# A change to a kernel

A Trainium2 kernel in Tile. Each change is traced through the code before it is run; then its result is given, and at the end why.

## The inputs

From the reference program:

~~~python
D_MODEL = 1024
BATCH = 1
SEQ = 256
DEPTH = 2
GRID_W = 64
CTX_LEN = 256
D_MIX = D_MODEL
F_GROUPS = 4
F_GROUP_DIM = 64
F_WIDTH = F_GROUPS * F_GROUP_DIM
MLA_HEADS = 8
QK_NOPE_DIM = 64
QK_ROPE_DIM = 32
V_HEAD_DIM = 64
MLA_WIDTH = MLA_HEADS * V_HEAD_DIM
Q_LORA_RANK = 256
KV_LORA_RANK = 128
CONV_WIDTH = D_MIX - F_WIDTH - MLA_WIDTH
CONV_KERNEL = 31
D_IN = F_WIDTH + Q_LORA_RANK + KV_LORA_RANK + QK_ROPE_DIM + 2 * CONV_WIDTH
SPLITS = (F_WIDTH,
          F_WIDTH + Q_LORA_RANK,
          F_WIDTH + Q_LORA_RANK + KV_LORA_RANK,
          F_WIDTH + Q_LORA_RANK + KV_LORA_RANK + QK_ROPE_DIM)
D_FF = 4 * D_MODEL
N_MOD = 6
ROPE_BASE = 10000.0
ROPE_AXIS_DIM = QK_ROPE_DIM // 2
ATTN_SCALE = (QK_NOPE_DIM + QK_ROPE_DIM) ** -0.5
Q_BLOCK = 128
EPS = 1e-6
DEPTH_2 = 1
N_BRANCH = 3
MIX_W = D_MODEL // 2
RWKV_HEAD = 64
RWKV_HEADS = MIX_W // RWKV_HEAD
RWKV_DECAY_RANK = 64
RWKV_A_RANK = 64
RWKV_G_RANK = 128
RWKV_GN_EPS = RWKV_HEAD * 1e-5
S5_GROUP = 16
def setup_inputs(seed=0):
    out = dict(first_inputs(seed))
    for name, value in second_inputs(seed + 1).items():
        if name != "x":
            out[name + "_2"] = value
    return out
def setup_inputs(seed=0):
    import zlib
    import numpy as np
    out = dict(_drawn_inputs(seed))
    spreads = {}
    factors = {'norm1_g': 3.886,
     'q_norm_g': 8.0,
     'kv_norm_g': 8.0,
     'b_dw': 8.0,
     'conv_ln_g': 4.95,
     'conv_ln_b': 8.0,
     'norm_mix_2': 3.165,
     'rw_w_up_2': 2.75,
     'rw_a0_2': 5.663,
     'rw_k_k_2': 64.0,
     'rw_k_a_2': 7.025,
     'rw_ln_w_2': 37.313,
     'rw_ln_b_2': 41.993,
     's5_a_re_2': 64.0,
     's5_a_im_2': 38.024,
     's5_b_re_2': 52.368,
     's5_b_im_2': 54.104,
     's5_c_re_2': 54.04,
     's5_c_im_2': 52.2,
     's5_log_step_2': 42.744,
     's5_b_glu_2': 64.0,
     'gla_norm_2': 7.646,
     'norm_mem_2': 8.0,
     'norm_xattn_2': 8.0,
     'norm_ffn_2': 17.091,
     'ffn_conv_b_2': 17.455,
     'norm_final_2': 7.968}
    for name, (base, spread) in spreads.items():
        noise = np.random.default_rng([zlib.crc32(name.encode()), seed]).standard_normal(out[name].shape)
        drawn = base * np.exp(spread * noise) if base else spread * noise
        out[name] = __import__('jax').numpy.asarray(drawn.astype(out[name].dtype))
    for name, factor in factors.items():
        out[name] = (out[name] * factor).astype(out[name].dtype)
    return out
~~~

## The kernel

This version passes the check below. Parts that the changes do not touch are left out, as marked.

~~~python
from contextlib import ExitStack, contextmanager
from types import SimpleNamespace
import numpy as np
import concourse.bacc as bacc
import concourse.bass as bass
import concourse.tile as tile
from concourse import mybir
from concourse.bass_utils import run_bass_kernel_spmd
F32 = mybir.dt.float32
F32R = mybir.dt.float32r
U32 = mybir.dt.uint32
AF = mybir.ActivationFunctionType
ALU = mybir.AluOpType
AX = mybir.AxisListType
PSUM = bass.MemoryType.PSUM
P = 128
T = 256
# ... lines 18 to 54 left out
    row = (n // 64).astype(np.float32)
# ... lines 56 to 86 left out
        at = 0
# ... lines 88 to 115 left out
    off, at = {}, 0
# ... lines 117 to 200 left out
        self.core, self.key, self.engine = core, key, engine
# ... lines 202 to 209 left out
        self.core, self.pool, self.bufs, self.slots = core, pool, bufs, {}
    def tile(self, shape, dt, tag=None, bufs=None, **kw):
        if tag is not None:
            kw.update(tag=tag, bufs=bufs or self.bufs)
        t = self.pool.tile(shape, dt, **kw)
        if tag is not None:
            used = self.core.used
            slots = self.slots.setdefault(tag, [])
            if len(slots) == kw["bufs"]:
                old = min(slots, key=lambda n: used.get(n, 0.0))
                slots.remove(old)
                used[t.name] = used.get(old, 0.0)
            slots.append(t.name)
        return t
# ... lines 224 to 231 left out
        self.columns = {}
# ... lines 233 to 241 left out
        row = ap.ap[0][0] or 1
# ... lines 243 to 290 left out
        at = max(self.clock[key], ready)
# ... lines 292 to 300 left out
        for ap, write in ops:
# ... lines 302 to 314 left out
        for ap, write in ops:
# ... lines 316 to 345 left out
    def sums(self, ones="ones"):
        g = self.g
        ps = g.psum("ax")
# ... lines 349 to 351 left out
class Early:
# ... lines 353 to 367 left out
    def shifts(self, blocks, pss):
# ... lines 369 to 371 left out
        V = g.nc.vector
# ... lines 373 to 377 left out
        sh = g.sm.tile([P, KD, 2, 2], F32R, tag="sh", bufs=1, name=g.nm("sh"))
        g.split(self.shift.rearrange("p i k -> p k i"), sh[:, :, 0], sh[:, :, 1])
        ps = g.psum("ax")
        for i, b in enumerate(blocks):
            for k, (wh, wl) in enumerate(b):
                g.nc.tensor.matmul(ps[:, 4 * i:4 * i + 4], wh, sh[:, k].rearrange("p q i -> p (q i)"), start=k == 0, stop=False,
                                   skip_group_check=True)
                g.nc.tensor.matmul(ps[:, 4 * i:4 * i + 2], wl, sh[:, k, 0], start=False, stop=k == KD - 1,
                                   skip_group_check=True)
# ... lines 387 to 398 left out
class Prog:
# ... lines 400 to 405 left out
        self.cp = pool
# ... lines 407 to 420 left out
    def c(self, name):
        p, o, n = C_OFF[name]
        return self.cst[p][:, o:o + n]
    def later(self, tile, after):
        self.nc.vector.tensor_copy(tile[:, 0:1], after[:, 0:1])
    def load_cst(self, part, pool, after=None):
# ... lines 427 to 450 left out
        if self.dump_to is not None and name in self.dump_to:
            self.nc.sync.dma_start(self.a[name], ap)
    def psum(self, tag="mm"):
        return self.ps.tile([P, 512], F32, tag=tag, bufs=self.nbanks[tag], name=self.nm(tag))
# ... lines 455 to 474 left out
        per = 1024 // wide
        per = per // kt * kt if kt <= per else (kt + 1) // 2 if wide == P else per
# ... lines 477 to 501 left out
        mm = self.nc.tensor.matmul
        mm(out, lh, rh, start=start, stop=False, **kw)
        mm(out, lh, rl, start=False, stop=False, **kw)
        mm(out, ll, rh, start=False, stop=stop, **kw)
# ... lines 506 to 509 left out
        at = 0
# ... lines 511 to 561 left out
        for _ in self.stream(jobs):
            pass
    def warm(self, after=None):
        t = self.sm.tile([P, 1], F32, tag="warm", bufs=1, name=self.nm("warm"))
        self.nc.scalar.activation(t, self.eps(4) if after is None else after, AF.Abs_reciprocal_sqrt, bias=self.eps(4))
# ... lines 567 to 603 left out
        for at in range(24):
# ... lines 605 to 629 left out
        for _ in range(n):
# ... lines 631 to 637 left out
    def scale1(self, mod, at, k=slice(None)):
# ... lines 639 to 646 left out
    def norm_mod(self, sq, mod, shift, streams, out, slot, early=None):
# ... lines 648 to 654 left out
        for k in range(KD):
            hi, lo = slot()
            t = self.tmp(n)
            if late:
                self.scale1(mod, shift + 1, slice(k, k + 1))
            for i in streams:
                s = slice(i * T, i * T + T)
                sh = mod[:, i, 8 * shift + k:8 * shift + k + 1]
                self.stt(t[:, s], self.x[k][:, s], s1[:, i, k:k + 1], r[:, s])
                nc.scalar.activation(hi[:, s], t[:, s], AF.Identity, bias=sh)
                self.stt(lo[:, s], t[:, s], sh, hi[:, s].bitcast(F32), ALU.add, ALU.subtract)
            out.append((hi, lo))
            yield
    def resid(self, mod, gate, streams, sq=None, early=None):
        def evac(m, ps):
            for i in streams:
                s = slice(i * T, i * T + T)
# ... lines 672 to 689 left out
    def memory(self):
# ... lines 691 to 693 left out
        ms = [self.tmp(T, "mem") for _ in range(KD)]
# ... lines 695 to 708 left out
        def keep(dst, ps):
            t = self.tmp(ps.shape[1], "kv")
            nc.scalar.copy(t, ps)
            nc.sync.dma_start(dst, t)
        def values():
            ps = [None]
            for ci in range(8):
                def load(ci=ci):
                    return self.wsplit(a["wv"][ci], 4, 1024, T)
                def run(wb, ci=ci):
                    if ci % 2 == 0:
                        ps[0] = self.psum("ax")
                    for k in range(4):
                        hi, lo = mn[4 * (ci % 2) + k]
                        for tau in range(2):
                            s = slice(tau * P, tau * P + P)
                            self.mm3(ps[0][:, tau * T:tau * T + T], hi[:, s], lo[:, s], *wb(k, 0), ci % 2 == k == tau == 0,
                                     ci % 2 == 1 and k == 3, skip_group_check=True)
# ... lines 727 to 730 left out
        def jobs():
            self.mark("mem.k")
            yield from self.jobs(a["wk"], KD, P, mn, T, lambda m, ps: keep(self.kd[:, m], ps[:, :T]), tag="ax")
# ... lines 734 to 749 left out
    def transposed(self, p, n):
        pt = self.psum("ax")
        for o in range(0, n, P):
            self.nc.tensor.transpose(pt[:, o:o + P], p[:, o:o + P], self.c("ident"))
        return pt
    @staticmethod
    def pipeline(n, stages, wait=lambda t: []):
# ... lines 757 to 761 left out
    def layer(self, l, sq):
        with self.banks(f"m{l}", mm=2, sc=2, ax=3), self.pool(f"tm{l}") as tp:
# ... lines 764 to 767 left out
        with ExitStack() as es:
            es.enter_context(self.banks(f"f{l}", mm=5, ax=2))
# ... lines 770 to 777 left out
    def mixer(self, l, sq):
# ... lines 779 to 786 left out
        names = ("u0", "u1", "ckv", "cq", "zf", "kv", "q")
# ... lines 788 to 803 left out
        def ev_in(m, ps):
# ... lines 805 to 813 left out
            elif k == "ckv":
                nc.scalar.copy(ckv, ps)
# ... lines 816 to 819 left out
            elif k[0] == "c":
                nc.scalar.copy(cq[j][:, :n], ps[:, :n])
                E["cq"].done = j == 1
            else:
                nc.scalar.copy(zf[j][:, :n], ps[:, :n])
# ... lines 825 to 833 left out
        def values_keys():
# ... lines 835 to 846 left out
            for tt in range(4):
                ps = self.psum()
                s = slice(tt * P, tt * P + P)
                self.mm3(ps, ckvn[0][:, s], ckvn[1][:, s], *wv, True, True)
                v = self.tmp(512, "v")
                nc.scalar.copy(v, ps)
# ... lines 853 to 870 left out
        def small(name, rhs, at):
            w = self.tm.tp.tile([P, 512], F32, tag=name, name=self.nm(name), bufs=1)
            self.later(w, zf[1])
            nc.sync.dma_start(w, a[f"{name}{l}"][0])
            yield
            for m in range(2):
                ps = self.psum("ax")
# ... lines 878 to 883 left out
        def fourier():
# ... lines 885 to 890 left out
            for tt in range(n // P):
                ps = self.psum("ax")
# ... lines 893 to 896 left out
                nc.scalar.copy(t, ps)
                ab.append(t)
                yield []
            for j in range(2):
                ps = self.psum("ax")
# ... lines 902 to 910 left out
                nc.scalar.copy(yf[j][:, :n], ps[:, :n])
                yield
            yield from end
        def conv():
# ... lines 915 to 930 left out
            ps = self.psum("ax")
# ... lines 932 to 947 left out
        def proj(pr):
            if pr % 2 == 0:
                pair_w["q"] = self.wsplit(a[f"w_uq{l}"][pr // 2], 2, 1024)
            wq = pair_w["q"]
            for e in range(2):
                hd = 2 * pr + e
# ... lines 954 to 961 left out
            self.mm3(ps, *wkv[0](0, pr), ckvn[0], ckvn[1], True, True)
            for e in range(2):
                kt_ = kts[2 * (pr % 2) + e]
                self.split(ps[64 * e:64 * e + 64, :], kt_[0:64, 0, :], kt_[0:64, 1, :])
        units = [(pr, si, qt, e) for pr in range(4) for si in streams for qt in range(2) for e in range(2)]
        per = len(units) // 4
        st = [{} for _ in units]
        def scores(t):
            pr, si, qt, e = units[t]
            if t % per == per - 3 and pr < 3:
                proj(pr + 1)
            q, kk = qs[2 * pr + e], kts[2 * (pr % 2) + e]
            k0 = 0 if si == 0 else 2
            nk = (4 - k0) * P
            f = slice(si * T + qt * P, si * T + qt * P + P)
# ... lines 977 to 982 left out
        def turn(t):
# ... lines 984 to 986 left out
            nc.scalar.copy(st[t]["pt"][:, :nk], pts[:, :nk])
        def values(t):
            pr, si, qt, e = units[t]
            if e == 0:
                return
            if t % per == 1:
                po[pr] = self.psum()
            k0, nk, f = (st[t][q] for q in ("k0", "nk", "f"))
            for kt in range(nk // P):
                for e in range(2):
                    hd = 2 * pr + e
                    nc.tensor.matmul(po[pr][64 * e:64 * e + 64, f], vt[k0 + kt][:, hd * 64:hd * 64 + 64],
                                     st[t - 1 + e]["pt"][:, kt * P:kt * P + P], start=kt == 0,
                                     stop=kt == nk // P - 1, tile_position=(0, 64 * e))
            if t % per == per - 1:
                cat[2 + pr] = slot()
                self.split(po[pr][:, :n], *cat[2 + pr])
        def attention():
# ... lines 1005 to 1007 left out
            for _ in range(4):
# ... lines 1009 to 1044 left out
        if l:
            for _ in filler.gen:
                pass
        for k in range(8):
            self.dump(f"cat{l}_{k}", cat[k][0].bitcast(F32))
# ... lines 1050 to 1063 left out
    def mlp(self, l, sq):
# ... lines 1065 to 1095 left out
        for _ in self.norm_mod(sq, mod, 3, streams, h, slot, self.early):
            next(first)
        self.mark(f"L{l}.mlp")
        for _ in first:
# ... lines 1100 to 1107 left out
        for qd in range(4):
            if qd < 3:
                for _ in up(qd + 1):
# ... lines 1111 to 1118 left out
        for k in range(8):
            self.dump(f"xl{l}_{k}", self.x[k])
        return sq
    def block1(self):
# ... lines 1123 to 1126 left out
        with ExitStack() as es:
# ... lines 1128 to 1136 left out
            cc = self.v("cc").rearrange("p (k i) -> p k i", i=2)
            self.cs = self.c1.tile([P, KD, 32], F32, name="cs")
            nc.vector.memset(self.cs, 0.0)
            nc.scalar.activation(self.cs[:, :, 0:2], cc, AF.Silu)
# ... lines 1141 to 1162 left out
        ps = sq.sums()
# ... lines 1164 to 1219 left out
    def halves(i):
        return slice(64 * (i % 2), 64 * (i % 2) + 64)
    def rwkv_in(self, h, done):
        nc = self.nc
        cp = self.rw
        mu = self.v("rw_mu")
        self.mark("rw.in")
        prs = [cp.tile([P, 2, T], F32, name=f"rw_in{q}") for q in range(7)]
        sh = [prs[i // 2][:, i % 2, :] for i in range(14)]
        def ev(m, ps):
            i = (12, 4, 5, 6, 7, 0, 1, 2, 3, 8, 9, 10, 11, 13)[m]
            t = sh[i]
# ... lines 1232 to 1235 left out
        self.rw_sh = prs, sh
        yield from self.jobs(self.a["w2_rw"], KD, P, h, T, ev, lead=2, early=self.early, lead2=1)
    def rwkv(self, out, ins):
        wa_, k_, r_, v_, all_ = ins
        yield wa_
        prs, sh = self.rw_sh
        nc = self.nc
        V = nc.vector
        mm = nc.tensor.matmul
        a = self.a
        cp = self.rw
        A3 = "p (c t) -> p c t"
        H3 = "p (h t) -> p h t"
        hp = cc_ = self.halves
        self.mark("rw.prep")
        r, k, v, wa, gd = sh[0:4], sh[4:8], sh[8:12], sh[12], sh[13]
        flat = [t.rearrange("p e t -> p (e t)") for t in prs]
        quads = [cp.tile([P, 1024], F32, name=f"rw_m{q}") for q in range(6)]
        tiles = [t[:, e * 512:e * 512 + 512] for t in quads for e in range(2)]
        half = [t[:, e * T:e * T + T] for t in tiles for e in range(2)]
        Tk = [cp.tile([P, 2, 512], F32, name=f"rw_tok{q}") for q in range(3)]
        Bt, Kt, Vt = Tk
        wup = Bt[:, 0, :]
        nc.sync.dma_start(wup, a["rw_up"])
        nc.scalar.activation(wa[0:64, :], wa[0:64, :], AF.Tanh)
        E = Kt.rearrange("p a b -> p (a b)")
        dec = cp.tile([P, 4, 4], F32, name="rw_dec")
        sig, av = half[0:4], half[4:8]
        for j in range(4):
            s = slice(j * P, j * P + P)
            pw = self.psum("ax")
            mm(pw[:, :T], wup[0:64, s], wa[0:64, :], start=True, stop=True)
            nc.scalar.activation(sig[j], pw[:, :T], AF.Sigmoid, bias=self.v("rw_w0")[:, j:j + 1])
            pq = self.psum("ax")
            mm(pq[:, :T], wup[64:128, s], wa[64:128, :], start=True, stop=True)
            nc.scalar.activation(av[j], pq[:, :T], AF.Sigmoid, bias=self.v("rw_a0")[:, j:j + 1])
            yield
        def tokens(q, src):
            for tau in range(2):
                pt = self.psum("ax")
                for j in range(4):
                    nc.tensor.transpose(pt[:, j * P:j * P + P], src[j][:, tau * P:tau * P + P], self.c("ident"))
                nc.scalar.copy(Tk[q][:, tau, :], pt)
        kkc = self.v("rw_k_k")
        yield k_
        cs, en, sq, rs = (half[8 + 4 * i:12 + 4 * i] for i in range(4))
        for j in range(4):
            V.tensor_tensor_scan(cs[j], self.c("scanm"), sig[j], 0.0, op0=ALU.mult, op1=ALU.add)
            nc.scalar.activation(sq[j], k[j], AF.Square, scale=kkc[:, j:j + 1])
        yield
        for p in range(2):
            pn = self.psum("ax")
            for j in range(2):
                mm(pn[:, j * T:j * T + T], self.c("blk"), sq[2 * p + j], start=True, stop=True)
            nc.scalar.activation(tiles[10 + p], pn, AF.Ln, bias=self.eps(1))
        yield []
        nc.scalar.activation(quads[5], quads[5], AF.Exp, scale=-0.5)
        for t in (quads[3], E):
            self.later(t, quads[5])
# ... lines 1295 to 1301 stand in the diff
            e_ = E[:, j * T:j * T + T].rearrange(A3, t=64)
            kac = self.v("rw_k_a")[:, j:j + 1]
            self.stt(rs[j], k[j], kkc[:, j:j + 1], rs[j])
            V.tensor_mul(sq[j], rs[j], av[j])
            V.tensor_scalar(av[j], av[j], kac, self.ka1[:, j:j + 1], op0=ALU.mult, op1=ALU.add)
            V.tensor_mul(av[j], k[j], av[j])
            V.tensor_mul(K[j], av[j], en[j])
            V.tensor_copy(AR[j][:, :, 0, 0], rs[j].rearrange(A3, t=64)[:, :, 0])
            V.tensor_mul(AR[j][:, :, 0, 1:64], rs[j].rearrange(A3, t=64)[:, :, 1:64], e_[:, :, 0:63])
            V.tensor_mul(AR[j][:, :, 1, :], r[j].rearrange(A3, t=64), e_)
            self.stt(av[j], r[j], self.v("rw_r_k")[:, j:j + 1], av[j])
            V.tensor_mul(B[j], sq[j], en[j])
            yield
        tokens(0, B)
        tokens(1, K)
        yield v_
        tokens(2, v)
        for p in range(2):
            pb = self.psum("ax")
            for j in range(2):
                mm(pb[:, j * T:j * T + T], self.c("blk"), av[2 * p + j], start=True, stop=True)
            V.tensor_mul(flat[4 + p], pb, flat[4 + p])
        yield all_
        nc.scalar.activation(gd, gd, AF.Sigmoid)
        yield self.ins
        yield []
        def bc(name, lo=0, n=8):
            return self.c(name)[:, lo:lo + 64].unsqueeze(1).to_broadcast([P, n, 64])
        self.mark("rw.mat")
        Ls, Ts, Us, MG = [], [], [], []
        for par in range(2):
            hr = slice(64 * par, 64 * par + 64)
            L = tiles[10 + par]
            pl = self.psum("ax")
            for tau in range(2):
                for j in range(4):
                    o = (4 * tau + j) * 64
                    for cc in range(2):
                        c = 2 * tau + cc
                        mm(pl[cc_(c), o:o + 64], AR[j][hr, c, 0, :], B[j][hr, c * 64:c * 64 + 64], start=True, stop=True)
            nc.scalar.copy(L, pl)
            yield []
            tms, u0 = tiles[par], tiles[2 + par]
            t3, u3 = tms.rearrange(H3, t=64), u0.rearrange(H3, t=64)
            V.tensor_mul(t3, L.rearrange(H3, t=64), bc("lv0n"))
            V.tensor_add(t3, t3, bc("eye64"))
            gm, hm, m_ = (t.rearrange(H3, t=64) for t in tiles[4 + 3 * par:7 + 3 * par])
            for src, lo, up in ((B, gm, None), (K, hm, m_)):
                for tau in range(2):
                    pp = self.psum("ax").rearrange("p (h e t) -> p h e t", h=4, e=2)
                    for j in range(4):
                        for cc in range(2):
                            c = 2 * tau + cc
                            mm(pp[cc_(c), j, :, :], src[j][hr, c * 64:c * 64 + 64], AR[j][hr, c, :, :],
                               start=True, stop=True)
                    qs = slice(4 * tau, 4 * tau + 4)
                    if up is None:
                        V.tensor_mul(u3[:, qs, :], pp[:, :, 0, :], bc("lv0tn", n=4))
                    else:
                        V.tensor_mul(up[:, qs, :], pp[:, :, 0, :], bc("up_s", n=4))
                    V.tensor_mul(lo[:, qs, :], pp[:, :, 1, :], bc("up_i", n=4))
                    yield []
            V.tensor_add(u3, u3, bc("eye64"))
            Ls.append(L)
            Ts.append(tms)
            Us.append(u0)
            MG.append((m_, gm, hm))
        def prod(lhs, rhs):
            p_ = self.psum("ax")
            for q in range(8):
                for cc in range(2):
                    f = slice(q * 64, q * 64 + 64)
                    mm(p_[cc_(cc), f], lhs[cc_(cc), f], rhs[cc_(cc), f], start=True, stop=True)
            return p_
        for l in range(5):
            ys = []
            for par in range(2):
                ll, y = flat[par], flat[2 + par]
                nc.gpsimd.tensor_mul(ll.rearrange(H3, t=64), Ls[par].rearrange(H3, t=64), bc("lv", 64 * l))
                py = prod(ll, Us[par])
                nc.scalar.copy(y, py)
                ys.append(y)
            yield [ys[0]]
            for par in range(2):
# ... lines 1386 to 1459 stand in the diff
            pm = self.psum("ax")
            mm(pm, self.c("blk"), Yp[p], start=True, stop=True)
            self.stt(Yp[p], pm, -1.0 / 64, Yp[p], ALU.mult, ALU.add)
            nc.scalar.activation(sq[p], Yp[p], AF.Square)
        yield
        for p in range(2):
            pm = self.psum("ax")
            mm(pm, self.c("blk"), sq[p], start=True, stop=True)
            nc.scalar.activation(rs[p], pm, AF.Ln, bias=self.eps(2), scale=1.0 / 64)
        nc.scalar.activation(quads[2], quads[2], AF.Exp, scale=-0.5)
        for p in range(2):
            V.tensor_mul(Yp[p], Yp[p], rs[p])
            for j in (2 * p, 2 * p + 1):
                V.tensor_scalar(Y[j], Y[j], self.v("rw_ln_w")[:, j:j + 1], self.v("rw_ln_b")[:, j:j + 1],
                                op0=ALU.mult, op1=ALU.add)
            V.tensor_add(Yp[p], Yp[p], flat[4 + p])
            V.tensor_mul(Yp[p], Yp[p], tiles[p])
        yield
        for j in range(4):
            self.dump(f"y_rw{j}", Y[j])
            out.append(Y[j])
    def columns2(self, after):
        nc = self.nc
        V = nc.vector
        pp = self.pre
        def t16(name, n=16):
            return pp.tile([P, n], F32, name="pre_" + name)
        self.mu1, self.ka1 = t16("mu1", 14), t16("ka1", 4)
        self.later(self.mu1, after)
        self.later(self.ka1, after)
        V.tensor_scalar(self.mu1, self.v("rw_mu"), -1.0, 1.0, op0=ALU.mult, op1=ALU.add)
        V.tensor_scalar(self.ka1, self.v("rw_k_a"), -1.0, 1.0, op0=ALU.mult, op1=ALU.add)
        ar, ai, ls = self.v("s5_a_re"), self.v("s5_a_im"), self.v("s5_ls")
        dt, mag, ang, k, h, sn, cs_ = (t16(n) for n in ("dt", "mag", "ang", "k", "h", "sn", "cs"))
        tmp = t16("tmp")
        self.later(dt, after)
# ... lines 1496 to 1501 left out
        V.tensor_scalar(k, k, magic, None, op0=ALU.subtract)
# ... lines 1503 to 1512 left out
        V.tensor_scalar(cs_, h, -2.0, 1.0, op0=ALU.mult, op1=ALU.add)
        nr, ni, den, fr, fi = dt, ang, k, t16("fr"), t16("fi")
        V.tensor_mul(nr, mag, cs_)
# ... lines 1516 to 1529 left out
        powers = [(cs_, sn)]
        for q in range(7):
            pr, pi = powers[-1]
            nr, ni = t16(f"pr{q + 1}"), t16(f"pi{q + 1}")
            V.tensor_mul(nr, pr, pr)
            V.tensor_mul(tmp, pi, pi)
            V.tensor_sub(nr, nr, tmp)
            self.stt(ni, pr, 2.0, pi)
            powers.append((nr, ni))
        pw = pp.tile([P, 4, 2, 16], F32, name="pre_pw")
        V.tensor_mul(pw[:, 0, 0], mag, cs_)
# ... lines 1541 to 1543 left out
        for at, q in ((1, 1), (3, 2)):
# ... lines 1545 to 1555 left out
    def s5_tables(self):
        nc = self.nc
        V = nc.vector
        m4, pw, powers, fr, fi = self.s5_pre
        cp = self.s5t
        tab = cp.tile([P, 2, 16, 64], F32, name="s5_tab")
# ... lines 1562 to 1566 left out
        frb, fib = (t.unsqueeze(2).to_broadcast([P, 16, 32]) for t in (fr, fi))
        cf = cp.tile([P, 2, 16, 32], F32, name="s5_cf")
# ... lines 1569 to 1579 left out
        for q, (pr, pi) in enumerate(powers):
            w = 1 << q
            prb = pr.unsqueeze(2).to_broadcast([P, 16, w])
            pib = pi.unsqueeze(2).to_broadcast([P, 16, w])
# ... lines 1584 to 1596 left out
    def s5(self, u, cp, ready):
        nc = self.nc
        V = nc.vector
        mm = nc.tensor.matmul
        m4, pw, tab, cf = self.s5_tab
        self.mark("s5.core")
        bw = cp.tile([P, 2, 4, P], F32, name="s5_b")
        bt = cp.tile([P, 2, 16, 32], F32, name="s5_bt")
# ... lines 1605 to 1610 left out
        m1, m2, m3, m_ = (scratch() for _ in range(4))
        zs = [scratch() for _ in range(4)]
        J4 = "p (j t) -> p j t"
        ins = [bw]
        for l in range(3):
            pps = []
            for e in range(2):
                pps.append(self.psum("fx"))
                wide = zs[2 * (l % 2) + e]
                nc.scalar.copy(wide.rearrange("p (j q c) -> p j q c", j=4, q=4),
                               pw[:, l, e].rearrange("p (q j) -> p j q", q=4).unsqueeze(3).to_broadcast([P, 4, 4, 32]))
                for jj in range(4):
                    mm(pps[e][:, jj * P:jj * P + P], wide[:, jj * P:jj * P + P], self.c("ident"), start=True, stop=True)
            yield
            t = cp.tile([P, 2, 4, P], F32, name=f"s5_in{l}")
# ... lines 1626 to 1636 left out
        d0 = cp.tile([P, 4, 64], F32, name="s5_d0")
        E4 = "p (j e t) -> p j e t"
        Z4 = "p (e j t) -> p e j t"
        for h in range(2):
            qs = (2 * h, 2 * h + 1)
            pj = [self.psum("fx") for _ in qs]
            for jj in range(4):
                for part in range(2):
                    for s in range(4):
                        for q, ps in zip(qs, pj):
                            r = slice(32 * q, 32 * q + 32)
                            for e in range(2):
                                hr = slice(64 * e, 64 * e + 64)
                                o = (2 * jj + part) * 64
                                mm(ps[hr, o:o + 64], ins[3 - s][r, part, jj, hr], u[jj][r, s * 64:s * 64 + 64],
                                   start=s == 0, stop=s == 3, tile_position=(32 * q, 64 * e))
                yield []
            for q, ps in zip(qs, pj):
                js = slice(4 * q, 4 * q + 4)
                co, si = (tab[:, e, js, :].unsqueeze(2).to_broadcast([P, 4, 2, 64]) for e in range(2))
# ... lines 1657 to 1663 left out
                V.tensor_mul(d0, self.c("scanm").rearrange(J4, t=64), m4[:, js].unsqueeze(2).to_broadcast([P, 4, 64]))
# ... lines 1665 to 1669 left out
                co, si = (tab[:, e, js, :].unsqueeze(1).to_broadcast([P, 2, 4, 64]) for e in range(2))
# ... lines 1671 to 1676 left out
        py = [self.psum("fx") for _ in range(2)]
        def to(q, jj, a, b):
            o = jj % 2 * T
            return py[jj // 2][32 * q:32 * q + 32, o + a:o + b]
        cl = cf
        other = cp.tile([P, 2, 16, 32], F32, name="s5_cl")
        for l in range(5):
            if l:
                ar, ai = (pw[:, 0, e].unsqueeze(2).to_broadcast([P, 16, 32]) for e in range(2))
# ... lines 1686 to 1694 left out
                for jj in range(4):
                    for part in range(2):
                        for q in range(4):
                            mm(to(q, jj, (l - 1) * 64 + 1, l * 64), cl[:, part, 4 * q + jj, :],
                               zs[q].rearrange(Z4, e=2, j=4)[:, part, jj, 0:63], start=False,
                               stop=l == 4 and part == 1, tile_position=(0, 32 * q), skip_group_check=True)
            if l < 4:
                pk = self.psum("ax")
# ... lines 1703 to 1707 left out
                kl = cp.tile([P, 4, 32], F32, tag="s5_k", bufs=2, name=self.nm("s5_k"))
                nc.scalar.copy(kl.rearrange("p j t -> p (j t)"), pk[:, :P])
                yield
                for jj in range(4):
                    for q in range(4):
                        r = slice(32 * q, 32 * q + 32)
                        mm(to(q, jj, l * 64, T), kl[r, jj, :], u[jj][r, 0:T - l * 64], start=l == jj % 2 == 0, stop=False,
                           tile_position=(32 * q, 32 * q), skip_group_check=True)
                yield []
        yield
        for jj in range(4):
            t = (m1, m2, m3, m_)[jj][:, :T]
            self.stt(t, u[jj], self.v("s5_d")[:, jj:jj + 1], py[jj // 2][:, jj % 2 * T:jj % 2 * T + T], ALU.mult, ALU.add)
            nc.scalar.activation(u[jj].rearrange("p (c s) -> p s c", s=4), t.rearrange("p (s c) -> p s c", s=4),
                                 AF.Gelu_apprx_tanh)
    def s5_glu(self, u, res):
        nc = self.nc
        ys = []
        for jj in range(4):
            hi, lo = self.hl(T, True)
            self.split(u[jj], hi, lo)
            ys.append((hi, lo))
# ... lines 1730 to 1737 left out
        return self.jobs(self.a["w2_glu"], 4, 256, ys, T, ev)
    def gla_in(self, h, cp, done):
# ... lines 1740 to 1742 left out
        gku = cp.tile([P, T], F32, name="gk_up")
        nc.sync.dma_start(gku, a["gk_up"])
        gkd = cp.tile([P, T], F32, name="gla_gkd")
        qk = [cp.tile([P, T], F32, name=f"gla_qk{m}") for m in range(4)]
        go = [cp.tile([P, T], F32, name=f"gla_go{m}") for m in range(4)]
        vt = [cp.tile([P, 512], F32, name=f"gla_v{tau}") for tau in range(2)]
        self.gla_t = gku, gkd, qk, go, vt
        gqk = [gkd] + qk
        yield from self.jobs(a["w2_gqk"], KD, P, h, T, lambda m, ps: nc.scalar.copy(gqk[m], ps[:, :T]))
        vps = []
        for ci in range(4):
            def load(ci=ci):
                return self.wsplit(a["w2_gv"][ci], 2, 1024, 512)
            def run(wb, ci=ci):
                if ci == 0:
                    vps.extend(self.psum() for _ in range(2))
                for k in range(2):
                    hi, lo = h[2 * ci + k]
                    for tau in range(2):
                        s = slice(tau * P, tau * P + P)
                        self.mm3(vps[tau], hi[:, s], lo[:, s], *wb(k, 0), ci == 0 and k == 0, ci == 3 and k == 1)
                if ci == 3:
                    for tau in range(2):
                        nc.scalar.copy(vt[tau], vps[tau])
# ... lines 1767 to 1772 left out
    def gla(self, cp, out, ins):
        yield ins
        nc = self.nc
        V = nc.vector
        mm = nc.tensor.matmul
        gku, gkd, qk, go, vt = self.gla_t
        hp = cc_ = self.halves
        self.mark("gla.prep")
        pz = self.psum("fx")
        for i in range(2):
            mm(pz[:, i * T:i * T + T], gku[0:16, i * P:i * P + P], gkd[0:16, :], start=True, stop=True)
        z, az = (cp.tile([P, 512], F32, name="gla_" + q) for q in ("z", "az"))
        for i in range(2):
            nc.scalar.activation(z[:, i * T:i * T + T], pz[:, i * T:i * T + T], AF.Identity,
# ... lines 1787 to 1791 left out
        cs = cp.tile([P, 2, 4, 64], F32, name="gla_cs")
# ... lines 1793 to 1795 left out
        eb = cp.tile([P, 2, 4, 64], F32, name="gla_eb")
# ... lines 1797 to 1801 left out
        for i in range(2):
            V.tensor_sub(e4[:, i], cs[:, i, :, 63:64].to_broadcast([P, 4, 64]), cs[:, i])
# ... lines 1804 to 1810 left out
        at = cp.tile([P, 2, 4, P], F32, name="gla_att")
# ... lines 1812 to 1814 left out
        for tau in range(2):
            for i in range(2):
                o = (2 * tau + i) * P
                nc.tensor.transpose(pt[:, o:o + P], kd[i][:, tau * P:tau * P + P], self.c("ident"))
        kt = cs.rearrange("p i c t -> p i (c t)")
        nc.scalar.copy(kt, pt.rearrange("p (a b) -> p a b", a=2))
        self.mark("gla.core")
        for par in range(2):
            hr = slice(64 * par, 64 * par + 64)
            pa = self.psum("fx")
            for c in range(4):
                for i in range(2):
                    o = ((c // 2) * 2 + i) * 64
                    s = slice(c * 64, c * 64 + 64)
                    mm(pa[cc_(c), o:o + 64], ki[i][hr, s], qd[i][hr, s], start=True, stop=True)
            for cc in range(2):
                r = slice(64 * cc, 64 * cc + 64)
                for tau in range(2):
                    V.copy_predicated(at[r, tau, par::2, r],
                                      self.c("up_i")[r].bitcast(U32).unsqueeze(1).to_broadcast([64, 2, 64]),
                                      pa[r, tau * P:tau * P + P].rearrange("p (i t) -> p i t", i=2))
            yield
        S = [None]
        for c in range(3):
            pu = self.psum("fx")
            tau = c // 2
            for hd in range(4):
                mm(pu[hp(hd), (hd // 2) * P:(hd // 2) * P + P], kt[cc_(c), tau, hd * 64:hd * 64 + 64],
                   vt[tau][cc_(c), hd * P:hd * P + P], start=True, stop=True)
            Sn = cp.tile([P, 4, P], F32, name=f"gla_S{c}")
            nc.gpsimd.memset(Sn, 0.0)
            for hd in range(4):
                r, i = hp(hd), hd // 2
                if c:
                    self.stt(Sn[r, hd], S[-1][r, hd], eb[r, i, c, 63:64], pu[r, i * P:i * P + P], ALU.mult, ALU.add)
                else:
                    V.tensor_copy(Sn[r, hd], pu[r, i * P:i * P + P])
            S.append(Sn)
            yield []
        for hd in range(4):
            yield
            po = self.psum("fx")
            for tau in range(2):
                mm(po[:, tau * P:tau * P + P], vt[tau][:, hd * P:hd * P + P], at[:, tau, hd, :], start=True, stop=False,
                   skip_group_check=True)
                for cc in range(2):
                    c = 2 * tau + cc
                    if c:
                        mm(po[:, c * 64:c * 64 + 64], S[c][:, hd, :], qd[hd // 2][:, c * 64:c * 64 + 64], start=False,
                           stop=cc == 1, skip_group_check=True)
            ov = self.tmp(T, "go")
            nc.scalar.copy(ov, po[:, :T])
# ... lines 1867 to 1886 left out
        V = self.nc.vector
# ... lines 1888 to 1896 left out
    def mixer2(self):
        nc = self.nc
        a = self.a
        with ExitStack() as es:
# ... lines 1901 to 1908 left out
            rin = [Chain() for _ in range(5)]
# ... lines 1910 to 1912 left out
            def inputs():
                def s5_in():
                    def ev(m, ps):
                        nc.scalar.copy(u[m].rearrange("p (s c) -> p c s", s=4),
# ... lines 1917 to 1935 left out
            cp = self.es.enter_context(self.pool("cst", side="right"))
            self.load_cst("c", cp)
            with self.pool("s5", side="right") as sp:
                def s5_():
                    yield from self.s5(u, sp, sin)
                def fill():
# ... lines 1942 to 1944 left out
                    yield from self.gates(h, 1, cp)
# ... lines 1946 to 1951 left out
                    yield from self.gates(h, 2, cp)
# ... lines 1953 to 1956 left out
                    yield from self.gates(h, 0, cp)
# ... lines 1958 to 1987 left out
    def xattn(self):
# ... lines 1989 to 1991 left out
        ms = [self.hl(T) for _ in range(KD)]
# ... lines 1993 to 2000 left out
        vt = [vt[tau::2] for tau in range(2)]
# ... lines 2002 to 2017 left out
        for _ in self.norm2(self.x2, g, sq, h, early):
            next(qs)
        self.mark("xa.q")
        for _ in qs:
# ... lines 2022 to 2025 left out
        st = [{} for _ in units]
        pt = {}
        def scores(t):
            hd, qt = units[t]
            sc = st[t]["sc"] = self.psum("sc")
            s = slice(qt * P, qt * P + P)
# ... lines 2032 to 2037 left out
        def turn(t):
            hd, qt = units[t]
            if qt == 0:
                pt[hd] = [self.hlt(T) for _ in range(2)]
            s = slice(qt * P, qt * P + P)
# ... lines 2043 to 2045 left out
        def values(t):
# ... lines 2047 to 2049 left out
            for dt in range(2):
                po = self.psum()
                for kt in range(2):
                    v = vt[kt][hd]
                    s = slice(dt * P, dt * P + P)
# ... lines 2055 to 2058 left out
        for _ in self.pipeline(len(units), ((1, probs), (0, scores), (2, turn), (3, values))):
# ... lines 2060 to 2069 left out
    def ffn(self, sq):
# ... lines 2071 to 2092 left out
        for _ in self.norm2(self.x2, self.v("norm_ffn"), sq, h, self.early):
            next(up)
        self.mark("ffn.up")
        for _ in up:
# ... lines 2097 to 2102 left out
    def block2(self):
        with ExitStack() as es:
            with self.es2, self.weights("mx", 3, 1024, 2) as self.w, self.banks("mix", mm=2, ax=4, fx=2):
# ... lines 2106 to 2108 left out
            es.enter_context(self.banks("xa", mm=3, sc=2, ax=3))
# ... lines 2110 to 2116 left out
    def load(self):
        nc = self.nc
        nc.sync.dma_start(self.vec, self.a["vec"])
        self.load_cst("a", self.cp)
# ... lines 2121 to 2158 left out
~~~

## The check

Each version is built for the chip and then run in the instruction-level simulator with its race detector on. The run must end, and the outputs must be finite and agree with the reference within bounds. A version can fail by a data race, a semaphore race, a deadlock, NaN or inf, wrong values, a read of memory that it has not written, or a refusal by the build. The simulator fills memory that was never written with NaN and refuses most reads of bytes that still belong to an earlier tile. Tile gives a tile its slot at its first write; tiles of one tag take their slots in the order in which the code first writes them, while other ready work may be reordered; a deadlock over slots is found when the kernel is built. The race detector takes semaphore waits and drains, with what follows from them, as order. Queue order serves between TensorE's matmuls and transposes, except in the row-tile case below; on another engine it does not order a compute instruction's write after an earlier compute instruction's read, whatever the distance. It also counts as data races, when nothing orders them, two engines on one PSUM bank and 32-partition quadrant, reads included; two matmuls from different row tiles of one tiling mode into one bank and quadrant; and two Pool instructions in which different Q7 cores both read or both write the same 16 partitions, the cores being counted from each operand's start partition. A wait on an engine's compute instruction covers its earlier compute instructions. Most reads of SBUF or PSUM bytes last written under another tensor's name are refused, padding included.

## Change 1, to the kernel above

~~~diff
--- before.py
+++ after.py
@@ -1295,7 +1295,8 @@
         nc.scalar.activation(quads[3], quads[2], AF.Exp, scale=DECAY)
         nc.scalar.activation(E, quads[2], AF.Exp, scale=-DECAY)
         nc.scalar.copy(dec, E.rearrange("p (j c t) -> p j c t", j=4, t=64)[:, :, :, 63])
-        AR = [cp.tile([P, 4, 2, 64], F32, name=f"rw_AR{j}") for j in range(4)]
+        ARs = cp.tile([P, 4, 4, 2, 64], F32, name="rw_AR")
+        AR = [ARs[:, j] for j in range(4)]
         yield r_
         B, K = r, k
         for j in range(4):
@@ -1386,74 +1387,113 @@
                 tms, u0, y = Ts[par], Us[par], ys[par]
                 if l < 4:
                     pt_ = prod(y, tms)
-                pu_ = prod(tms, y)
-                if l < 4:
+                    pu_ = prod(tms, y)
                     V.tensor_sub(tms, tms, pt_)
                     V.tensor_sub(u0, u0, pu_)
+                    yield [Us[0] if par else ys[1]]
                 else:
-                    V.tensor_sub(u0, pu_, u0)
-                yield [Us[0] if par else ys[1]]
+                    pt_ = prod(y, tms)
+                    V.tensor_sub(tms, pt_, tms)
+                    yield [] if par else [ys[1]]
         self.mark("rw.state")
-        Sp = [t.rearrange("p (j e t) -> p j e t", j=4, e=2) for t in tiles[10:12]]
-        for q in range(2):
-            nc.gpsimd.memset(Sp[q], 0.0)
+        At, MV = flat[0:2], flat[2:4]
+        for tau in range(2):
+            pt_ = self.psum("ax")
+            for j in range(4):
+                for cc in range(2):
+                    mm(pt_[cc_(cc), j * P:j * P + P], AR[j][:, 2 * tau + cc, 0, :], self.c("ident"), start=True, stop=True)
+            nc.scalar.copy(At[tau], pt_)
+            pv = self.psum("ax")
+            for hd in range(8):
+                f = slice(hd * 64, hd * 64 + 64)
+                for cc in range(2):
+                    mm(pv[cc_(cc), f], MG[hd % 2][0][cc_(cc), 4 * tau + hd // 2, :], Vt[cc_(cc), tau, f], start=True,
+                       stop=True)
+            nc.scalar.copy(MV[tau], pv)
+            yield []
+        UB, UG = (tiles[2], tiles[10]), (tiles[3], tiles[11])
+        yield [Ts[1]]
+        for tau in range(2):
+            for out_, rhs in ((UB, None), (UG, 1)):
+                pu_ = self.psum("ax")
+                for hd in range(8):
+                    f = slice(hd * 64, hd * 64 + 64)
+                    q = 4 * tau + hd // 2
+                    for cc in range(2):
+                        r = cc_(cc)
+                        mm(pu_[r, f], Ts[hd % 2][r, q * 64:q * 64 + 64], MG[hd % 2][rhs][r, q, :] if rhs else Bt[r, tau, f],
+                           start=True, stop=True)
+                if rhs:
+                    nc.scalar.copy(out_[tau], pu_)
+                else:
+                    V.tensor_copy(out_[tau], pu_)
+        yield [UB[0], UB[1]]
+        Rt = tiles[4].rearrange("p (c j t) -> p c j t", c=2, j=4)
+        Ss = [None] + [t.rearrange("p (j t) -> p j t", j=4) for t in (tiles[7][:, :T], tiles[7][:, T:], sh[12])]
+        pq = [self.psum("ax") for _ in range(2)]
+        pS = [pq[0][:, :T], pq[1][:, :T], pq[0][:, T:]]
+        def each(c):
+            for hd in range(8):
+                yield hp(hd), hd // 2, cc_(c), c // 2, slice(hd * 64, hd * 64 + 64)
+        def q_(c):
+            for hp_, j, r, tau, f in each(c):
+                o = pS[c][hp_, j * 64:j * 64 + 64]
+                mm(o, UB[tau][r, f], MV[tau][r, f], start=c < 2 and j == 0, stop=False, skip_group_check=True)
+                mm(o, Kt[r, tau, f], Vt[r, tau, f], start=False, stop=c == 0, skip_group_check=True)
+        q_(0)
+        V.tensor_mul(Ss[1], pS[0].rearrange("p (j t) -> p j t", j=4), dec[:, :, 0:1].to_broadcast([P, 4, 64]))
+        q_(1)
+        q_(2)
+        for c in (1, 2):
+            pr = self.psum("ax")
+            for hp_, j, r, tau, f in each(c):
+                mm(pr[hp_, j * 64:j * 64 + 64], At[tau][r, f], UB[tau][r, f], start=True, stop=True)
+            V.tensor_add(Rt[:, c - 1], pr[:, :T].rearrange("p (j t) -> p j t", j=4), bc("eye64", n=4))
+        yield [Rt]
+        def next_(c):
+            for hp_, j, r, tau, f in each(c):
+                mm(pS[c][hp_, j * 64:j * 64 + 64], Rt[hp_, c - 1, j, :], Ss[c][hp_, j, :], start=False, stop=True,
+                   skip_group_check=True)
+            V.tensor_mul(Ss[c + 1], pS[c].rearrange("p (j t) -> p j t", j=4), dec[:, :, c:c + 1].to_broadcast([P, 4, 64]))
+        next_(1)
+        yield [UG[1]]
+        for b in (1, 2, 3):
+            pz = self.psum("ax")
+            for hp_, j, r, tau, f in each(b):
+                mm(pz[hp_, j * 64:j * 64 + 64], At[tau][r, f], UG[tau][r, f], start=True, stop=True)
+            V.tensor_add(ARs[:, :, b, 1, :], ARs[:, :, b, 1, :], pz[:, :T].rearrange("p (j t) -> p j t", j=4))
+            if b == 1:
+                yield [Ss[2]]
+                next_(2)
         Y = sh[0:4]
         G = half[0:4]
-        gup = flat[0]
+        gup = tiles[4]
+        self.later(gup, Ss[3][:, 0])
         nc.sync.dma_start(gup, a["rw_gup"])
+        py = [self.psum("ax").rearrange("p (j c t) -> p j c t", j=4, c=2) for _ in range(2)]
+        for c in (0, 2, 1, 3):
+            for hp_, j, r, tau, f in each(c):
+                o = py[c % 2][hp_, j, c // 2, :]
+                mm(o, MV[tau][r, f], UG[tau][r, f], start=c < 2 and j == 0, stop=False, skip_group_check=True)
+                mm(o, Vt[r, tau, f], MG[hp_.start // 64][2][r, 4 * tau + j, :], start=False, stop=c == 0,
+                   skip_group_check=True)
+            if c == 2:
+                yield []
+        yield [Ss[3], ARs]
+        for c in (3, 1, 2):
+            for hp_, j, r, tau, f in each(c):
+                mm(py[c % 2][hp_, j, c // 2, :], Ss[c][hp_, j, :], AR[j][hp_, c, 1, :], start=False, stop=True,
+                   skip_group_check=True)
+        for p in range(2):
+            yp = flat[p].rearrange("p (j c i t) -> p j c i t", j=2, c=2, i=2)
+            nc.scalar.copy(yp[:, :, :, 0], py[0][:, 2 * p:2 * p + 2])
+            V.tensor_copy(yp[:, :, :, 1], py[1][:, 2 * p:2 * p + 2])
+        yield [gup]
         for j in range(4):
             pg = self.psum("ax")
             mm(pg[:, :T], gup[:, j * P:j * P + P], gd, start=True, stop=True)
             nc.scalar.copy(G[j], pg[:, :T])
-        for c in range(4):
-            tau, cs_ = c // 2, cc_(c)
-            S, Sn = Sp[c % 2], Sp[(c + 1) % 2]
-            px = self.psum("ax")
-            for hd in range(8):
-                o = px[cs_, hd * 64:hd * 64 + 64]
-                q = 4 * tau + hd // 2
-                if c:
-                    mm(o, AR[hd // 2][:, c, 0, :], S[:, hd // 2, hd % 2, :], start=True, stop=False)
-                mm(o, MG[hd % 2][0][cs_, q, :], Vt[cs_, tau, hd * 64:hd * 64 + 64], start=c == 0, stop=True)
-            xn, sa = flat[2], flat[3]
-            nc.scalar.copy(xn[cs_, :], px[cs_, :])
-            yield
-            pa = self.psum("ax")
-            for hd in range(8):
-                q = (4 * tau + hd // 2) * 64
-                f = slice(hd * 64, hd * 64 + 64)
-                mm(pa[cs_, f], Us[hd % 2][cs_, q:q + 64], xn[cs_, f], start=True, stop=True)
-            nc.scalar.copy(sa[cs_, :], pa[cs_, :])
-            yield
-            if c < 3:
-                pS = self.psum("ax")
-                for hd in range(8):
-                    f = slice(hd * 64, hd * 64 + 64)
-                    o = pS[hp(hd), (hd // 2) * 64:(hd // 2) * 64 + 64]
-                    mm(o, Bt[cs_, tau, f], sa[cs_, f], start=True, stop=False)
-                    mm(o, Kt[cs_, tau, f], Vt[cs_, tau, f], start=False, stop=True)
-                p3 = pS[:, :T].rearrange("p (j t) -> p j t", t=64)
-                for e in range(2):
-                    hr = slice(64 * e, 64 * e + 64)
-                    dc = dec[hr, :, c:c + 1].to_broadcast([64, 4, 64])
-                    so = Sn[hr, :, e, :]
-                    if c:
-                        V.tensor_add(so, S[hr, :, e, :], p3[hr])
-                        V.tensor_mul(so, so, dc)
-                    else:
-                        V.tensor_mul(so, p3[hr], dc)
-            py = self.psum("ax")
-            for hd in range(8):
-                f = slice(hd * 64, hd * 64 + 64)
-                q = 4 * tau + hd // 2
-                o = py[hp(hd), (hd // 2) * 64:(hd // 2) * 64 + 64]
-                if c:
-                    mm(o, S[:, hd // 2, hd % 2, :], AR[hd // 2][:, c, 1, :], start=True, stop=False)
-                mm(o, sa[cs_, f], MG[hd % 2][1][cs_, q, :], start=c == 0, stop=False)
-                mm(o, Vt[cs_, tau, f], MG[hd % 2][2][cs_, q, :], start=False, stop=True)
-            for j in range(4):
-                nc.scalar.copy(Y[j][:, c * 64:c * 64 + 64], py[:, j * 64:j * 64 + 64])
-            yield
+        yield [flat[0], flat[1]]
         self.mark("rw.out")
         Yp, sq, rs = flat[0:2], tiles[2:4], tiles[4:6]
         for p in range(2):
~~~

### Trace

1. The diff, hunk by hunk.
- Hunk 1: four `rw_AR{j}` tiles become one tile `ARs` [P,4,4,2,64]; `AR[j]` are views of it.
- Hunk 2a: at l=4, `tms = pt_ - tms` replaces `u0 = pu_ - u0`.
- Hunk 2b: `Sp`, its memsets and the chunk loop go. `At`, `MV` (flat[0:4]), `UB`, `UG` (tiles 2, 10, 3, 11), `Rt` (tiles[4]) and `Ss` (tiles[7], sh[12]) come in.
- Hunk 2c: PSUM tiles `pq[0]`, `pq[1]` hold three accumulators `pS`; `pr`, `pz` are new "ax" tiles (4 slots).
- Hunk 2d: `gup` moves to tiles[4]; `py[0]`, `py[1]` accumulate the outputs; the `G` loop moves last.

2. `ARs`: four times 2 KiB becomes 8 KiB per partition, the same total. The loop writes `[:, :, 0, 0]`, `[:, :, 0, 1:64]` and `[:, :, 1, :]` for j=0..3, so every byte is written before `At` or the `tensor_add` reads it.

3. Row tiles. The Trainium skill, "TensorE: Matmul & The Clock Gate", says the tile row comes from the start partition of `lhsT`/`rhs` and the tile column from the output's start partition. The Trainium skill, "PSUM — Partial Sum Buffer", warns that two TensorE writes from different row tiles of one tiling mode into one bank and quadrant collide unless software synchronises them. Each new matmul is therefore listed by row tile, output partitions and bank.
- `pt_` (At): K=128, M=64, a single row tile.
- `pv`, `pu_`: operands and output are both on `cc_(cc)`. Row tile 0 writes quadrants 0-1 and row tile 64 writes quadrants 2-3, so they are disjoint.
- `pr`, `pz`: one c per PSUM tile, so one row tile per tile.

4. `pq`. `q_(c)` takes operands on `r = cc_(c)` with K=64, M=64. It writes output partitions `hp_`, which alternate 0:64 and 64:128.
- `q_(0)`: row tile 0, bank `pq[0]`, columns 0:256.
- `q_(1)`: row tile 64, bank `pq[1]`.
- `q_(2)`: row tile 0, bank `pq[0]`, columns 256:512.
The parity split keeps the `q_` calls apart from each other. Does it also hold for `next_`?

5. `next_(1)` writes `pS[1][hp_, ...]` from `Rt[hp_, 0, j, :]` and `Ss[1][hp_, j, :]`, so its row tile is `hp_`.
- hd=0: row tile 0 into quadrants 0-1 of `pq[1]`, where `q_(1)` wrote from row tile 64. The mode is the same 64x64, so an order is needed.
- `Rt[:, 0]` comes from a VectorE `tensor_add` that waits on the `pr` matmuls for c=1.
- The code issues those matmuls after `q_(1)` and `q_(2)`, and a wait on a TensorE instruction covers its earlier ones. Their inputs `At[0]`, `UB[0]` are ready no later than those of `q_(1)`, but `pr` needs a free slot.
- If the queue keeps the code's order, the chain `q_(1)`, `pr`, add, `next_(1)` closes the pair.
- `next_(2)` needs `Ss[2]`, produced after `next_(1)`, and `Rt[:, 1]`, so `q_(2)` is covered the same way.

6. `py`. The first loop runs c=0 and c=2 into `py[0]` from row tile 0, then c=1 and c=3 into `py[1]` from row tile 64. Both write all four quadrants. The second loop runs c=3, 1, 2 with operands `Ss[c][hp_]` and `AR[j][hp_, c, 1]`, so its row tile is `hp_`.
- c=3, hd=0: row tile 0 into quadrants 0-1 of `py[1]`, columns j=0, half 1. The first loop's c=3 matmuls from row tile 64 write exactly these bytes, and its hd=6 matmuls write the same bank and quadrants shortly before.
- c=2, odd hd: row tile 64 into quadrants 2-3 of `py[0]`, last written from row tile 0.

7. Does any semaphore order the second loop after the first? The waits of c=3, hd=0 are these:
- `Ss[3]`: a VectorE `tensor_mul` waiting on the `next_(2)` matmuls.
- `AR[0][.., 3, 1]`: a VectorE `tensor_add` waiting on `pz` for b=3.
Both TensorE producers stand before `py = [...]` in the code. A wait on them covers earlier matmuls, not the first `py` loop, which follows. No other engine reads or writes `py` between the two loops; the first reads are the copies into `yp` after both. Only TensorE queue order links the pair, and the check does not accept that across row tiles. `yield [Ss[3], ARs]` names no product of the `py` matmuls. The lines that consume the yields are left out. The old code avoided this case: its state matmul used all 128 partitions of a zero-padded `S`, a different tiling mode.

8. Could reordering rescue it? The first loop's c=3 needs only `MV[1]`, `UG[1]`, `Vt`, `MG`, so it could be issued ahead of `pz` b=3 if it had a slot first.
- The "ax" tiles in writing order are `pq0`, `pq1`, `pr`, `pr`, `pz1`, `pz2`, `pz3`, `py0`, `py1`.
- Tiles of one tag are first written in code order, so the first write of `py[1]` follows the first write of `pz3`.
- The first loop issues 16 matmuls for c=1 and then 16 for c=3 into `py[1]`. All of them up to c=3's hd=6 would have to slip inside the eight matmuls of `pz3`, or ahead of the last `next_(2)` matmul, whose inputs are ready earlier.
The pair stays unordered on the code's order and on nearly any other.

9. Written bits.
- `pq[0]`: `start=c < 2 and j == 0` starts hd=0 on quadrants 0-1 and hd=1 on quadrants 2-3. Later j and all of `q_(2)` find clear bits and overwrite, then `next_(2)` adds.
- `py[0]`: c=0, j=0 starts both halves and c=2 overwrites its own columns. `py[1]` does the same with c=1 and c=3.
The values are consistent.

10. Slots. `pq0` lives until `Ss[3]` and `pq1` until `Ss[2]`; `pr` and `pz` each free after one add. `py0`, `py1` then take freed slots, and so do the `pg` tiles. No cycle appears among the printed lines. The interleaving of other "ax" users at the yields is left out.

11. SBUF reuse.
- `Rt` overwrites `gm` of par 0 after `UG` has read it; `Ss[1]`, `Ss[2]` overwrite `gm` of par 1. `m_` and `hm` stay live for `MV` and `py`.
- tiles 2 and 3 are free once l=4 has read `Us`.
- `gup` lands on `Rt` after `next_(2)`, gated by `later`.
- `G` in tiles 0 and 1 follows the last read of `Ts`.
- VectorE reads one PSUM input in each new add and multiply. The copies of `py[0]` (ScalarE) and `py[1]` (VectorE) use different banks.

12. Weighing. Build, slots, written bits and reuse close on the printed lines. The algebra of the rewrite was not proved, but a value error would be reported only after the run. The pair in steps 6 to 8 is met first: the row-tile-64 matmuls of the first `py` loop and the row-tile-0 state matmuls of c=3 write one bank and quadrant with no semaphore between them. The forecast is a data race on `py[1]`; the main doubt is the unseen yield handling.

Verdict before the run: it fails with a data race (chance of passing: 17 in 100).

### Result

The version failed with a data race.

~~~text
PsumBankConflict: PSUM bank conflict (core 0): PE WRITE(ax_1997_12804) and the earlier PE WRITE(ax_1997_12804) both use PSUM bank 3, partitions 0-31, and nothing orders them: the earlier instruction is PE instruction #7780 and engine PE is only synchronized with PE instructions through #7706. PSUM collision: two Tensor Engine matmuls from different row tiles (stationary operands at SBUF partitions 64 and 0, tiling mode 64x64) write the same PSUM bank quadrant (partitions 0-63 and 0-63) without ordering. The PE array runs different row tiles of one tiling mode concurrently; on trn2 this is NRT error 1004 (PSUM_COLLISION) at 4 or more fp32 columns per matmul and silently wrong sums at 1-2 columns.
Prior Instruction I-12880 :  PE Matmult out=[dt.float32@ax_1997_12804_set+448:[[512, 64], [1, 64]]] in=[dt.float32@rw_m2_10024_set+66496:[[1024, 64], [1, 64]], dt.float32@rw_tok2_10030_set+66432:[[1024, 64], [1, 64]]] start_tensor_calc=False stop_tensor_calc=False tile_size=(64, 64) tile_position=(64, 0) 
Current Instruction I-12902 :  PE Matmult wait:S[DVE_49]>=1483 out=[dt.float32@ax_1997_12804_set+64:[[512, 64], [1, 64]]] in=[dt.float32@rw_AR_10283_set+448:[[2048, 64], [1, 64]], dt.float32@rw_in6_9869_set:[[512, 64], [1, 64]]] start_tensor_calc=False stop_tensor_calc=True tile_size=(64, 64) tile_position=(0, 0) 
~~~

## Trying a fix

Steps 6 and 7 found it: I-12880 (#7780) is the first `py` loop's c=3, hd=6 matmul, row tile 64; I-12902 is c=3, hd=0 of `Ss[3]`, row tile 0, synchronized only through #7706. The state products need banks of their own; c=2's odd heads on `py[0]` share the slip.

~~~diff
--- before.py
+++ after.py
@@ -1480,13 +1480,16 @@
             if c == 2:
                 yield []
+        yps = [flat[p].rearrange("p (j c i t) -> p j c i t", j=2, c=2, i=2) for p in range(2)]
+        for p in range(2):
+            nc.scalar.copy(yps[p][:, :, :, 0], py[0][:, 2 * p:2 * p + 2])
+            V.tensor_copy(yps[p][:, :, :, 1], py[1][:, 2 * p:2 * p + 2])
         yield [Ss[3], ARs]
+        px = [self.psum("ax").rearrange("p (j c t) -> p j c t", j=4, c=2) for _ in range(2)]
         for c in (3, 1, 2):
             for hp_, j, r, tau, f in each(c):
-                mm(py[c % 2][hp_, j, c // 2, :], Ss[c][hp_, j, :], AR[j][hp_, c, 1, :], start=False, stop=True,
-                   skip_group_check=True)
+                mm(px[c % 2][hp_, j, c // 2, :], Ss[c][hp_, j, :], AR[j][hp_, c, 1, :], start=True, stop=True)
         for p in range(2):
-            yp = flat[p].rearrange("p (j c i t) -> p j c i t", j=2, c=2, i=2)
-            nc.scalar.copy(yp[:, :, :, 0], py[0][:, 2 * p:2 * p + 2])
-            V.tensor_copy(yp[:, :, :, 1], py[1][:, 2 * p:2 * p + 2])
+            V.tensor_add(yps[p][:, :, 1, 0], yps[p][:, :, 1, 0], px[0][:, 2 * p:2 * p + 2, 1])
+            V.tensor_add(yps[p][:, :, :, 1], yps[p][:, :, :, 1], px[1][:, 2 * p:2 * p + 2])
         yield [gup]
         for j in range(4):
~~~

In `px`, row tile 0 writes only partitions 0-63 and row tile 64 only 64-127. A reused slot waits for its old tile's reads, hence for that tile's matmuls. `py` drains into `flat[0:2]`, whose `At` is dead after `pz`; each add has one PSUM input and chunk 0 needs none. The two further "ax" tiles fit four slots and release without a cycle. Remaining risks are interleaving at left-out lines and values never compared so far. Chance of passing: 80 in 100.

The patched version passed the check.

The run confirms the cure in the simulator; it was not run on a chip. `px` separates the row tiles, so no wait was added for the pair. Banks of their own were not the only cure: the rule would also have been met by a wait that orders the state matmuls after the first `py` loop. The patch gives up summing the state terms in PSUM: two more "ax" tiles and four `V.tensor_add` calls join them in SBUF. All other rewritten parts stay. The printed lines show no further place to mend; the slot count beside other "ax" users was tested only as a whole.

## Why change 1 failed

The rule is in the Trainium skill, "PSUM — Partial Sum Buffer": different row tiles of one tiling mode writing one bank and quadrant need synchronisation. Before the change each chunk had its own `py`, whose 64-partition operands all came from `cs_`, one row tile. Its state matmul used all 128 partitions of `S`, another tiling mode. A chip risks error 1004 whenever the 64-column matmuls overlap (not run).

The trace in hindsight. Steps 6 and 7 decided it and hold: they named c=3, hd=0 against the row-tile-64 writes into `py[1]`.

Step 7 left the yield handling open, and step 8's "whose inputs are ready earlier" was a guess about scheduling. The message settles the outcome for the reported pair, though not when those inputs were ready.

Step 5 rested on queue order and step 10 on the left-out interleaving of "ax" users. The patched version keeps `q_` and `next_` as they were and passes in the simulator, as it does with two more "ax" tiles. The second pair of step 6, c=2 odd hd in `py[0]`, is absent from the patched version. Its pass also supports the algebra left unproved in step 12.

To carry over. When a change makes several matmuls of one tiling mode write one PSUM bank, accumulating or not, list each one's operand start partition and output quadrants. Where the row tile changes within a bank and quadrant, check that an explicit TensorE drain stands between the groups, or that a wait before the later group covers a matmul issued at or after the earlier group's last write there.
